# A change to a kernel

A Trainium2 kernel in Tile. Each change is traced through the code before it is run; then its result is given, and at the end why.

## The inputs

From the reference program:

~~~python
D_MODEL = 1024
BATCH = 1
SEQ = 512
DEPTH = 1
MEM_LEN = 256
HEAD_DIM = 64
N_MIXERS = 4
MIX_W = 256
Q_BLOCK = 128
NSA_HEADS = 4
NSA_KV_HEADS = 2
NSA_GROUP = NSA_HEADS // NSA_KV_HEADS
CMP_LEN = 32
CMP_STRIDE = 16
CMP_HID = 256
SEL_BLOCK = 64
SEL_TOPK = 8
WINDOW = 512
FORCE_SCORE = 1e4
SB_HEADS = 4
RNN_W = 256
RNN_BLOCKS = 4
RNN_BW = RNN_W // RNN_BLOCKS
CONV_W = 4
LRU_C = 8.0
MLA_HEADS = 4
MLA_Q_RANK = 192
MLA_KV_RANK = 128
MLA_NOPE = 64
MLA_ROPE = 32
MLA_V = 64
ROPE_THETA = 10000.0
X_HEADS = 4
X_HEAD_DIM = 128
N_GROUPS = 4
EXPERTS_PER_GROUP = 8
N_EXPERTS = N_GROUPS * EXPERTS_PER_GROUP
TOPK_IN_GROUP = 2
D_EXPERT = 512
EXPERT_CHUNK = 256
DN_ALPHA = (2.0 * DEPTH) ** 0.25
DN_BETA = (8.0 * DEPTH) ** -0.25
LN_EPS = 1e-5
RMS_EPS = 1e-6
IN_OFFSETS = tuple(int(o) for o in np.concatenate([[0], np.cumsum(IN_SPLITS)[:-1]]))
N_IN = sum(IN_SPLITS)
kernel_name = 'hybrid_nsa_sb_rglru_mla_hmoe_deepnorm'
~~~

The reference program's inputs, by name, type and shape:

~~~text
x: float32 [1, 512, 1024]
mem: float32 [1, 256, 1024]
w_in: float32 [1, 1024, 6764]
nsa_cmp_pos: float32 [1, 2, 32, 64]
nsa_cmp_w1: float32 [1, 2, 2048, 256]
nsa_cmp_w2: float32 [1, 2, 256, 64]
rnn_conv_w: float32 [1, 4, 256]
rnn_conv_b: float32 [1, 256]
rnn_ga_w: float32 [1, 4, 64, 64]
rnn_ga_b: float32 [1, 256]
rnn_gx_w: float32 [1, 4, 64, 64]
rnn_gx_b: float32 [1, 256]
rnn_lambda: float32 [1, 256]
mla_q_norm: float32 [1, 192]
mla_kv_norm: float32 [1, 128]
mla_w_uq: float32 [1, 192, 384]
mla_w_ukv: float32 [1, 128, 512]
w_branch: float32 [1, 4, 256, 1024]
w_out: float32 [1, 1024, 1024]
ln1_g: float32 [1, 1024]
ln1_b: float32 [1, 1024]
x_wq: float32 [1, 1024, 512]
x_wkv: float32 [1, 1024, 1024]
x_wo: float32 [1, 512, 1024]
ln2_g: float32 [1, 1024]
ln2_b: float32 [1, 1024]
moe_rg_w: float32 [1, 1024, 4]
moe_rg_b: float32 [1, 4]
moe_re_w: float32 [1, 1024, 32]
moe_re_b: float32 [1, 32]
moe_w_gu: float32 [1, 32, 1024, 1024]
moe_w_down: float32 [1, 32, 512, 1024]
ln3_g: float32 [1, 1024]
ln3_b: float32 [1, 1024]
~~~

## The kernel

This version passes the check below. Parts that the changes do not touch are left out, as marked.

~~~python
from contextlib import ExitStack
import numpy as np
import concourse.bass as bass
import concourse.bacc as bacc
import concourse.tile as tile
from concourse import mybir
from concourse.bass_utils import run_bass_kernel_spmd
F32 = mybir.dt.float32
F32R = mybir.dt.float32r
BF16 = mybir.dt.bfloat16
I32 = mybir.dt.int32
U32 = mybir.dt.uint32
AF = mybir.ActivationFunctionType
ALU = mybir.AluOpType
AX = mybir.AxisListType
PSUM = bass.MemoryType.PSUM
S = 512
D = 1024
NT = 4
NK = 8
E = 32
ALPHA = 2.0 ** 0.25
NEG = -1.0e30
SLOT = 64
SHARED = ((0, 0), (0, 1))
RW = 40
RING = 9, 2, 8, 10, 2
EARLY = 3
IN_BUFS = 23
S_BUFS = 8
SW = 520
BR_BUFS = 4
_W = (256, 128, 128, 128, 128, 128, 128, 12, 256, 256, 256, 256, 256, 192, 128, 32, 4096)
_O = np.concatenate([[0], np.cumsum(_W)[:-1]]).astype(int)
(O_AQ, O_AKC, O_AVC, O_AKS, O_AVS, O_AKW, O_AVW, O_AG, O_BQ, O_BK, O_BV, O_CX, O_CG, O_DCQ, O_DCKV,
 O_DKR, O_MG) = [int(o) for o in _O]
N_IN = int(sum(_W))
T_KC, T_VC, T_Q0, T_Q1, T_KS, T_KW, T_MIX, T_BQ0, T_BQ1, T_BK0, T_BK1, T_CKV, T_CQ, T_X0, T_X1, T_G0, T_G1 = range(17)
def _r(a, n):
    return np.arange(a, a + n)
_TILES = [
    _r(O_AKC, 128), _r(O_AVC, 128), _r(O_AQ, 128), _r(O_AQ + 128, 128), _r(O_AKS, 128), _r(O_AKW, 128),
    np.concatenate([_r(O_DCQ + 128, 64), _r(O_DKR, 32), _r(O_AG, 12), np.full(20, N_IN)]),
    _r(O_BQ, 128), _r(O_BQ + 128, 128), _r(O_BK, 128), _r(O_BK + 128, 128),
    _r(O_DCKV, 128), _r(O_DCQ, 128),
    _r(O_CX, 128), _r(O_CX + 128, 128), _r(O_CG, 128), _r(O_CG + 128, 128),
]
_C_IDENT = 0
_C_ALIBI = 128
_C_CAUSAL = _C_ALIBI + 512
_C_SB1 = _C_CAUSAL + 512
_C_SB0 = _C_SB1 + 128
_C_END = _C_SB0 + 128
_C_CMP = _C_END
_C_ROPE = _C_CMP + 512
_C_PERM = _C_ROPE + 512
_C_ALL = _C_PERM + 128
_M_IOTA = 0
_M_IDX = 0
_M_GRP = 256
_M_END = _M_GRP + 32
_M_TRI = _M_END
_M_ALL = _M_TRI + 128
_P_CONVW = 0
_P_CONVB = 8
_P_GAB = 10
_P_GXB = 12
_P_LAM = 14
_P_QN = 16
_P_KVN = 18
_P_POS = 19
_P_W2 = 51
_P_END = _P_W2 + 256
# ... lines 74 to 105 left out
def _ktiles(w, n):
    k, c = w.shape
    return np.ascontiguousarray(w.reshape(k // 128, 128, c // n, n).transpose(2, 1, 0, 3))
def _prep(inp):
# ... lines 110 to 151 left out
    w = np.zeros((128, 2, 2, 128), f)
    for o, n in enumerate(("rnn_ga_w", "rnn_gx_w")):
        for i in range(4):
            t, s = divmod(i, 2)
# ... lines 156 to 169 left out
def f32(ap):
    return ap.bitcast(F32)
class K:
    def __init__(self, tc, a, dbg=None):
        self.tc, self.nc, self.a, self.dbg = tc, tc.nc, a, dbg or {}
        self.n = 0
    def t(self, pool, shape, dt=F32, tag=None, bufs=None):
        self.n += 1
        kw = {} if bufs is None else {"bufs": bufs}
        return pool.tile(shape, dt, tag=tag, name=f"{tag}_{self.n}", **kw)
    def pool(self, st, name, bufs=1, **kw):
        return st.enter_context(self.tc.tile_pool(name=name, bufs=bufs, **kw))
    def dump(self, name, ap):
        if name in self.dbg:
            self.nc.sync.dma_start(self.dbg[name], ap)
    def raw(self, src, wp=None):
        t = self.t(wp or self.wp, [128, 1024], F32, "raw", 3)
        self.nc.sync.dma_start(t, src)
        return t
    def split(self, h, l, src):
        self.nc.scalar.activation(h, src, AF.Copy)
        self.nc.vector.tensor_tensor(l, src, f32(h), op=ALU.subtract)
    def wsplit(self, src, pool=False, r=None, wp=None):
        r = self.raw(src, wp) if r is None else r
        h = self.t(wp or self.wp, [128, 1024], F32R, "wh", 2 if wp is None else 3)
        l = self.t(wp or self.wp, [128, 1024], F32R, "wl", 2 if wp is None else 3)
        self.nc.scalar.activation(h, r, AF.Copy)
        (self.nc.gpsimd if pool else self.nc.vector).tensor_tensor(l, r, f32(h), op=ALU.subtract)
        return h, l
    def recip(self, t):
        for i in range(0, t.shape[1], 128):
            self.nc.vector.reciprocal(t[:, i:i + 128], t[:, i:i + 128])
    def mm(self, out, lhsT, rhs, start, stop):
        self.nc.tensor.matmul(out, lhsT, rhs, start=start, stop=stop, skip_group_check=True)
    def mm3(self, out, pairs, start=True, stop=True):
        n = len(pairs)
        for s in range(3):
            for i, (lh, ll, rh, rl) in enumerate(pairs):
                self.mm(out, ll if s == 2 else lh, rl if s == 1 else rh, start and s == 0 and i == 0,
                        stop and s == 2 and i == n - 1)
    def build(self):
        with ExitStack() as st:
            self.base = self.pool(st, "base")
            self.ident = self.t(self.base, [128, 128], F32, "ident")
            self.wp = self.pool(st, "wp")
            self.front()
            self.right = self.pool(st, "right", side="right")
            self.engines = {e.engine for e in (self.nc.tensor, self.nc.vector, self.nc.scalar)}
            with ExitStack() as order:
                self.mid(st, order)
                self.moe(st, order)
    def front(self):
        nc, a = self.nc, self.a
# ... lines 223 to 271 left out
    def cc(self, o, n):
        return self.cst[:, o - 128:o - 128 + n]
    def pp(self, o, n=1):
        return self.prm[:, o:o + n]
    def first_loads(self):
# ... lines 277 to 280 left out
        def weight(i, half):
            r, h, l = [z[:, 512 * half:512 * half + 512] for z in w[i]]
            nc.sync.dma_start(r, a["winf"][(T_KC, T_VC)[i]][:, 512 * half:512 * half + 512])
            nc.scalar.activation(h, r, AF.Copy)
            (nc.gpsimd if i else nc.vector).tensor_tensor(l, r, f32(h), op=ALU.subtract)
        def column(k):
            r = self.t(self.ip, [128, 512], F32, "in", IN_BUFS)
            nc.sync.dma_start(r, a["xT"][k])
            self.split(self.XH[:, k, :], self.XL[:, k, :], r)
# ... lines 290 to 296 left out
        weight(1, 1)
        for k in range(4, NK):
            column(k)
        return w, self.raw(a["winf"][T_Q0])
    def first_proj(self, w):
        ps = [self.t(self.ps, [128, 512], F32, "mm", 3) for _ in range(2)]
        for i in range(2):
            for k in range(NK):
                _, h, l = [z[:, 128 * k:128 * k + 128] for z in w[i]]
                for s, (x, y) in enumerate(((h, self.XH), (h, self.XL), (l, self.XH))):
                    self.mm(ps[i], x, y[:, k, :], k == 0 and s == 0, k == NK - 1 and s == 2)
        return ps
    def proj(self, t, r=None):
        h, l = self.wsplit(self.a["winf"][t], r=r)
        ps = self.t(self.ps, [128, 512], F32, "mm", 3)
        self.mm3(ps, [(h[:, 128 * k:128 * k + 128], l[:, 128 * k:128 * k + 128], self.XH[:, k, :], self.XL[:, k, :])
                      for k in range(NK)])
        return ps
    def copy_out(self, ps, tag=None, bufs=None):
        t = self.t(self.ip, [128, 512], F32, tag, bufs) if tag else self.t(self.fp, [128, SW], F32, "S", S_BUFS)[:, :512]
        self.nc.scalar.activation(t, ps, AF.Copy)
        return t
    def stack_q(self, ps, scales=(1.0, 1.0)):
        nc = self.nc
        out = []
        for i in range(2):
            own, oth = slice(64 * i, 64 * i + 64), slice(64 - 64 * i, 128 - 64 * i)
            s = self.t(self.ip, [128, 512], F32R, "in", IN_BUFS)
            nc.scalar.activation(s[own], ps[own], AF.Copy, scale=scales[i])
            nc.vector.scalar_tensor_tensor(s[oth], ps[own], scales[i], f32(s[own]), op0=ALU.mult, op1=ALU.subtract)
            out.append(s)
        return out
    def stack_k(self, ps):
        nc = self.nc
        out = []
        for i in range(2):
            own, oth = slice(64 * i, 64 * i + 64), slice(64 - 64 * i, 128 - 64 * i)
            kh = self.t(self.ip, [128, 512], F32R, "in", IN_BUFS)
            kl = self.t(self.ip, [128, 512], F32R, "in", IN_BUFS)
            nc.scalar.activation(kh[own], ps[own], AF.Copy)
            nc.vector.tensor_tensor(kl[own], ps[own], f32(kh[own]), op=ALU.subtract)
            nc.scalar.activation(kh[oth], f32(kh[own]), AF.Copy)
            nc.vector.tensor_copy(kl[oth], f32(kl[own]))
            out.append((kh, kl))
        return out
    def nsa_gates(self):
        nc = self.nc
        p = self.t(self.ps, [128, 512], F32, "t", 2)
        for q in range(NT):
            nc.tensor.transpose(p[:, 128 * q:128 * q + 128], self.tmix[:, 128 * q:128 * q + 128], self.ident)
        g = self.t(self.cp, [128, 4, 12], F32, "g12")
        nc.scalar.activation(g, p.rearrange("p (q c) -> p q c", c=128)[:, :, 96:108], AF.Tanh, scale=0.5)
        nc.vector.tensor_scalar(g, g, 0.5, 0.5, op0=ALU.mult, op1=ALU.add)
        self.g12 = g
    def values(self):
        acc = [self.t(self.ps, [128, 512], F32, "mm", 3) for _ in range(3)] + [self.t(self.ps, [128, 512], F32, "o", 1)]
        for c in range(4):
            h, l = self.wsplit(self.a["wv"][c])
            for q in range(NT):
                self.mm3(acc[q], [(self.XH[:, 2 * c + i, 128 * q:128 * q + 128], self.XL[:, 2 * c + i, 128 * q:128 * q + 128],
                                   h[:, 512 * i:512 * i + 512], l[:, 512 * i:512 * i + 512]) for i in range(2)],
                         start=c == 0, stop=c == 3)
        self.v = []
        for q in range(NT):
            t = self.t(self.ip, [128, 512], F32, "in", IN_BUFS)
            self.nc.scalar.activation(t, acc[q], AF.Copy)
            self.v.append(t)
    def gelu2(self, x, n):
        nc = self.nc
        s = self.stile()[:, :n]
        nc.scalar.activation(s, x, AF.Square)
        nc.vector.tensor_scalar(s, s, 0.044715, 1.0, op0=ALU.mult, op1=ALU.add)
        nc.vector.tensor_tensor(s, s, x, op=ALU.mult)
        nc.scalar.activation(s, s, AF.Tanh, scale=float(np.sqrt(2.0 / np.pi)))
        nc.vector.scalar_tensor_tensor(s, s, 1.0, x, op0=ALU.add, op1=ALU.mult)
        return s
    def stile(self):
        return self.t(self.fp, [128, SW], F32, "S", S_BUFS)
# ... lines 375 to 417 left out
        pt = self.t(self.ps, [128, 512], F32, "t", 2)
        for k in range(2):
            nc.tensor.transpose(pt[:, 128 * k:128 * k + 128], hid[:, 128 * k:128 * k + 128], self.ident)
        hT = self.stile()[:, :256].rearrange("p (k c) -> p k c", c=128)
# ... lines 422 to 463 left out
        pt = self.t(self.ps, [128, 512], F32, "t", 2)
# ... lines 465 to 486 left out
    def softmax(self, score, bias, scale, gate=None):
        nc, fp = self.nc, self.fp
        sm = self.t(fp, [128, 2, 4], F32, "sm", 4)
        tiles = []
# ... lines 491 to 507 left out
    def score64(self, qs, kh, kl):
        def f(q):
            n = max(256, 128 * (q + 1))
            ps = self.t(self.ps, [128, 512], F32, "s", 2)
            for i, k in enumerate((kh, kl)):
                self.mm(ps[:, :n], qs[:, 128 * q:128 * q + 128], k[:, :n], i == 0, i == 1)
            return ps
        return f
    def pv(self, o, half, pts, vcol, start, stop):
        for kt, p in pts:
            self.mm(o[64 * half:64 * half + 64, 128 * kt:512], self.v[kt][:, vcol:vcol + 64], p,
                    start and kt == 0, stop and kt == NT - 1)
    def branch(self, o):
        h = self.t(self.fp, [128, 512], F32R, "brh", BR_BUFS)
        l = self.t(self.fp, [128, 512], F32R, "brl", BR_BUFS)
        self.split(h, l, o)
        return h, l
# ... lines 525 to 538 left out
    def sb_proj(self):
        qs = self.stack_q(self.proj(T_BQ0)) + self.stack_q(self.proj(T_BQ1))
        ks = self.stack_k(self.proj(T_BK0)) + self.stack_k(self.proj(T_BK1))
        return qs, ks
# ... lines 543 to 573 left out
        nc, fp, ip, ps = self.nc, self.fp, self.ip, self.ps
# ... lines 575 to 660 left out
                def score(q, qh=qh, ql=ql, kh=khs[h], kl=kls[h]):
                    n = max(256, 128 * (q + 1))
                    sp = self.t(ps, [128, 512], F32, "s", 2)
                    tk = slice(128 * q, 128 * q + 128)
                    self.mm3(sp[:, :n], [(qh[0:96, tk], ql[0:96, tk], kh[0:96, :n], kl[0:96, :n])])
                    return sp
# ... lines 667 to 776 left out
    def mixed(self, mix):
        nc = self.nc
        self.XH = self.t(self.base, [128, 8, 512], F32R, "XH")
        self.XL = self.t(self.base, [128, 8, 512], F32R, "XL")
        for d in range(8):
            nc.scalar.activation(self.XH[:, d, :], mix[d], AF.Copy, scale=0.5)
            nc.vector.scalar_tensor_tensor(self.XL[:, d, :], mix[d], 0.5, f32(self.XH[:, d, :]), op0=ALU.mult, op1=ALU.subtract)
    def load_ln(self, pool, name, tag=None, bufs=None, queue=None):
        src = self.a[name]
        out = []
        for i in range(2):
            t = self.t(pool, [128, 1024], F32, tag[i] if tag else f"ln{i}", bufs)
            (queue or self.nc.gpsimd).dma_start(t, bass.AP(tensor=src.tensor, offset=src.offset + 1024 * i, ap=[[0, 128], [1, 1024]]))
            out.append(t)
        return out
    def residual(self, stat, q, ch, p, scale):
        z = self.xt[q][:, 512 * ch:512 * ch + 512]
        self.nc.vector.scalar_tensor_tensor(z, z, scale, p, op0=ALU.mult, op1=ALU.add, accum_out=stat[:, ch:ch + 1])
    def norm_whole(self, z, stat, scr):
        nc = self.nc
        c = lambda i: stat[:, i:i + 1]
        nc.vector.tensor_scalar(c(2), c(0), c(1), -1.0 / D, op0=ALU.add, op1=ALU.mult)
        nc.scalar.activation(scr, z, AF.Square, bias=c(2), accum_out=c(3))
        nc.vector.tensor_scalar(c(4), c(3), 1.0 / D, 1e-5, op0=ALU.mult, op1=ALU.add)
        nc.gpsimd.tensor_tensor(c(5), c(4), self.mhalf, op=ALU.pow)
    def norm_square(self, stat, q, ch, scr):
        c = lambda i: stat[:, i:i + 1]
        if ch == 0:
            self.nc.vector.tensor_scalar(c(8), c(0), -2.0 / D ** 1.5, None, op0=ALU.mult)
        cs = slice(512 * ch, 512 * ch + 512)
        self.nc.scalar.activation(scr, self.xt[q][:, cs], AF.Square, scale=D ** -0.5, bias=c(8), accum_out=c(3 + ch))
    def norm_stats(self, stat):
        nc = self.nc
        c = lambda i: stat[:, i:i + 1]
        nc.vector.tensor_tensor(c(9), c(1), c(0), op=ALU.subtract)
        nc.vector.tensor_scalar(c(2), c(0), c(1), -1.0 / D, op0=ALU.add, op1=ALU.mult)
        nc.vector.tensor_scalar(c(7), c(9), -1.0 / D ** 2, None, op0=ALU.mult)
        nc.vector.tensor_scalar(c(7), c(9), c(7), 1e-5, op0=ALU.mult, op1=ALU.add)
    def norm_rstd(self, stat):
        nc = self.nc
        c = lambda i: stat[:, i:i + 1]
        nc.vector.scalar_tensor_tensor(c(3), c(3), c(7), c(4), op0=ALU.add, op1=ALU.add)
        nc.gpsimd.tensor_tensor(c(5), c(3), self.mhalf, op=ALU.pow)
        nc.gpsimd.tensor_tensor(c(6), c(2), c(5), op=ALU.mult)
    def norm_apply(self, z, stat, gb):
        nc = self.nc
        c = lambda i: stat[:, i:i + 1]
        for h in range(2):
            cs = slice(512 * h, 512 * h + 512)
            nc.vector.scalar_tensor_tensor(z[:, cs], z[:, cs], c(2), gb[0][:, cs], op0=ALU.add, op1=ALU.mult)
            nc.vector.scalar_tensor_tensor(z[:, cs], z[:, cs], c(5), gb[1][:, cs], op0=ALU.mult, op1=ALU.add)
    def gains(self, ps, ch):
        out = []
        for i in range(2):
            p = self.t(ps, [128, 512], F32, "acc", 4)
            for k in range(4):
                r = NK * i + 4 * ch + k
                self.mm(p[:, 128 * k:128 * k + 128], self.gbt[:, r:r + 1].to_broadcast([128, 128]), self.ident, True, True)
            out.append(p)
        return out
    def rejoin(self):
        self.xt = [self.t(self.right, [128, 1024], F32, f"xt{q}", 1) for q in range(NT)]
        for cs in (slice(0, 512), slice(512, 1024)):
            for q in range(NT):
                self.nc.gpsimd.tensor_tensor(self.xt[q][:, cs], f32(self.XH[q][:, cs]), f32(self.XL[q][:, cs]), op=ALU.add)
    def regain(self, ch, gb):
        for q in range(NT):
            z = self.xt[q][:, 512 * ch:512 * ch + 512]
            self.nc.vector.tensor_tensor(z, z, gb[0], op=ALU.mult)
            self.nc.vector.tensor_tensor(z, z, gb[1], op=ALU.add)
    def mid(self, outer, order):
        nc, a = self.nc, self.a
        self.xt = []
# ... lines 850 to 857 left out
        self.m0 = self.right
        self.ops = self.pool(outer, "ops", space=PSUM)
        with ExitStack() as st:
# ... lines 861 to 870 left out
            XH, XL = self.XH, self.XL
# ... lines 872 to 910 left out
            TH = self.t(self.base, [128, 8, 512], F32R, "XH")
            TL = self.t(self.base, [128, 8, 512], F32R, "XL")
# ... lines 913 to 940 left out
            def run(g):
                for _ in g:
                    pass
# ... lines 944 to 998 left out
            def attend(f):
                po = self.t(ps, [128, 512], F32, "acc", 4)
                for m in range(2):
                    self.mm(po, vm[:, m, 128 * f:128 * f + 128], probs[f][m], m == 0, m == 1)
                self.split(oh[:, f, :], ol[:, f, :], po)
            acc, wide = {}, []
            def widen(k, pool):
                if k < 2:
                    h = self.t(self.wp, [128, 1024], F32R, "wh", 2)
                    l = self.t(self.wp, [128, 1024], F32R, "wl", 2)
                else:
                    h, l = base[:, 2 * k - 4, :], base[:, 2 * k - 3, :]
                nc.scalar.activation(h, raw[k], AF.Copy)
                (nc.gpsimd if pool else nc.vector).tensor_tensor(l, raw[k], f32(h), op=ALU.subtract)
                wide.append((h, l))
            def out(q, ch, ks, tag="acc"):
                tk, cs = slice(128 * q, 128 * q + 128), slice(512 * ch, 512 * ch + 512)
                if (q, ch) not in acc:
                    acc[q, ch] = self.t(ps, [128, 512], F32, tag, 4 if tag == "acc" else 2)
                for k in ks:
                    h, l = wide[k]
                    for s in range(3):
                        self.mm(acc[q, ch], (ol if s == 2 else oh)[:, k, tk], (l if s == 1 else h)[:, cs],
                                k == 0 and s == 0, k == 3 and s == 2)
            run(project(0))
            ws.append(self.wsplit(a["wq"][2]))
            run(project(1))
            ws.append(self.wsplit(a["wq"][3]))
            score(0)
            run(project(2))
# ... lines 1029 to 1033 left out
            g = project(3)
            next(g)
            attend(0)
            run(g)
# ... lines 1038 to 1062 left out
            def rest(q, ch):
                self.residual(stat[q], q, ch, acc[q, ch], ALPHA)
                square(q, ch)
            def square(q, ch):
                self.norm_square(stat[q], q, ch, self.t(mq, [128, 1024], BF16, "sq")[:, :512])
                if ch == 1:
                    self.norm_stats(stat[q])
            def turn_z(q, ch):
                if ch == 0:
                    zT[q] = self.t(mq, [128, 8, 128], F32, "zT", 2)
                p = self.t(ps, [128, 512], F32, "t", 2)
                for k in range(4):
                    kk = 4 * ch + k
                    nc.tensor.transpose(p[:, 128 * k:128 * k + 128], self.xt[q][:, 128 * kk:128 * kk + 128], self.ident)
                nc.scalar.activation(zT[q][:, 4 * ch:4 * ch + 4, :], p.rearrange("p (k c) -> p k c", c=128), AF.Copy)
            def logits(q, ks=range(NK)):
                if q not in pls:
                    pls[q] = pls[q - 1][:, 256:512] if q % 2 else self.t(ps, [128, 512], F32, "s", 2)
                for k in ks:
                    self.mm(pls[q][:, :RW], zT[q][:, k, :], rw[:, k, :], k == 0, k == NK - 1)
            def spread(q):
                z = self.xt[q]
                nc.scalar.activation(z, z, AF.Identity, scale=stat[q][:, 5:6], bias=stat[q][:, 6:7])
                nc.scalar.activation(self.XH[q], z, AF.Copy)
                for ch in range(2):
                    cs = slice(512 * ch, 512 * ch + 512)
                    nc.gpsimd.tensor_tensor(self.XL[q][:, cs], z[:, cs], f32(self.XH[q][:, cs]), op=ALU.subtract)
            def pick(q):
                return self.route(mq, q, pls[q][:, :RW], rb, stat[q])
            def choose(*g, n=99):
                while g and n:
                    g = [r for r in g if next(r, self) is None]
                    n -= 1
            hot = {}
            def mark(q):
                yield from self.place(mq, q, pls[q][:, 128:128 + E])
                hot[q] = yield from self.onehot_steps(q, self.sid[q], 256)
# ... lines 1100 to 1104 left out
            def layer(k):
                for t in late:
                    out(*t, [k])
# ... lines 1108 to 1129 left out
            one = mark(1)
            next(one)
            layer(2)
            two = pick(2)
# ... lines 1134 to 1136 left out
            rest(3, 0)
            self.residual(stat[3], 3, 1, acc[3, 1], ALPHA)
            self.blocks = [self.t(ps, [128, 2, 256], F32, "acc", 4) for _ in range(4)]
            self.collect(hot[0], 0, range(2))
            turn_z(3, 0)
            turn_z(3, 1)
            square(3, 1)
            choose(two, one)
            fin(3)
            logits(3, range(4))
            logits(3, range(4, 8))
            two = mark(2)
            next(two)
            self.collect(hot[1], 1, range(2))
            self.collect(hot[0], 0, range(2, 4))
# ... lines 1152 to 1155 left out
            three = mark(3)
            next(three)
            self.collect(hot[2], 2, range(2, 4))
            choose(three)
# ... lines 1160 to 1179 left out
    def router_weights(self, bw, mp, ps, rw, rb, gbt):
        nc = self.nc
        bw = bw[:, :8 * RW].rearrange("p (k c) -> p k c", c=RW)
        sw = self.t(mp, [128, 2, RW], F32, "sw")
        nc.vector.tensor_tensor(bw, rw, gbt[:, 8:16].unsqueeze(2).to_broadcast([128, 8, RW]), op=ALU.mult)
        nc.vector.tensor_tensor(rw, rw, gbt[:, 0:8].unsqueeze(2).to_broadcast([128, 8, RW]), op=ALU.mult)
        for i, w in enumerate((rw, bw)):
            nc.vector.tensor_reduce(sw[:, i], w.rearrange("p k c -> p c k"), axis=AX.X, op=ALU.add)
        p = self.t(ps, [128, 512], F32, "s", 2)
        self.mm(p[:, :2 * RW], self.ones, sw.rearrange("p a c -> p (a c)"), True, True)
        nc.vector.tensor_copy(rb[:, 0], p[:, 0:RW])
        nc.vector.tensor_tensor(rb[:, 1], rb[:, 1], p[:, RW:2 * RW], op=ALU.add)
# ... lines 1192 to 1244 left out
    def route_weights(self, mp, ps):
# ... lines 1246 to 1252 left out
        nc.vector.tensor_copy(self.cnt, sc[:, 0, 0:1])
        nc.vector.tensor_tensor(gl, gl, mx[:, :, 0, 0:1].to_broadcast([128, 4, 4]), op=ALU.subtract)
        nc.scalar.activation(gl, gl, AF.Exp)
        nc.vector.tensor_tensor(c(0), mx[:, :, 1, 1:2], mx[:, :, 1, 0:1], op=ALU.subtract)
        nc.scalar.activation(c(0), c(0), AF.Exp)
        nc.vector.tensor_reduce(sc[:, 1], gl, axis=AX.X, op=ALU.add)
# ... lines 1259 to 1261 left out
    def onehot_steps(self, q, rel, n):
        nc = self.nc
        oh = self.t(self.m0, [128, 256], F32R, f"oh{q}", 1)[:, :n]
        io = self.mc[:, _M_IOTA:_M_IOTA + n]
        t = self.t(self.m0, [128, 256], F32, "wt", 3)[:, :n]
        nc.vector.tensor_scalar(t, io, rel[:, 0:1], None, op0=ALU.is_equal)
        yield
        nc.vector.scalar_tensor_tensor(oh, io, rel[:, 1:2], t, op0=ALU.is_equal, op1=ALU.add)
        return oh
    def onehots(self, rel, n):
        steps = [self.onehot_steps(q, rel[q], n) for q in range(NT)]
        out = []
        for i in range(0, NT, 2):
            for g in steps[i:i + 2]:
                next(g)
            out += [self.last(g) for g in steps[i:i + 2]]
        return out
    def last(self, g):
        try:
            while True:
                next(g)
        except StopIteration as e:
            return e.value
    def weigh(self, rel, n):
        nc = self.nc
        io = self.mc[:, _M_IOTA:_M_IOTA + n]
        wo = [self.t(self.m0, [128, 256], F32, f"oh{q}", 1)[:, :n] for q in range(NT)]
        for q in range(NT):
            t = [self.t(self.m0, [128, 256], F32, "wt", 3)[:, :n] for _ in range(2)]
            for j in range(2):
                nc.vector.tensor_scalar(t[j], io, rel[q][:, j:j + 1], self.w[:, q, j:j + 1], op0=ALU.is_equal, op1=ALU.mult)
            nc.vector.tensor_tensor(wo[q], t[0], t[1], op=ALU.add)
        return wo
    def collect(self, oh, q, bs, blocks=None):
        for b in bs:
            p = (blocks or self.blocks)[b]
            for i in range(2):
                d = 2 * b + i
                for j, xs in enumerate((self.XH, self.XL)):
                    self.mm(p[:, i, :oh.shape[1]], xs[q][:, 128 * d:128 * d + 128], oh, q == 0 and i == 0 and j == 0, q == NT - 1 and j == 1)
    def deliver(self, p, b, dst):
        for k, t in enumerate(dst):
            w = t.shape[2]
            for d in (2 * b, 2 * b + 1):
                self.nc.scalar.activation(t[:, d, :], p[:, d - 2 * b, w * k:w * k + w], AF.Identity,
                                          scale=self.gbt[:, d:d + 1], bias=self.gbt[:, NK + d:NK + d + 1])
    def gather(self, ps, oh, dst, work=iter(())):
        for b in range(4):
            p = self.t(ps, [128, 2, 256], F32, "acc", 4)
            for q in range(NT):
                self.collect(oh[q], q, [b], {b: p})
            self.deliver(p, b, dst)
            next(work, None)
            next(work, None)
    def slots(self, mp, ps, wo, cols):
        nc = self.nc
        n = cols.stop - cols.start
        pt = self.t(ps, [128, 512], F32, "s", 2)
        for q in range(NT):
            nc.tensor.transpose(pt[:n, 128 * q:128 * q + 128], wo[q][:, cols], self.ident)
        ohT = self.t(mp, [128, 512], F32R, "ohT", 2)
        ws = self.t(mp, [128, 1], F32, "ws", 3)
        nc.scalar.activation(ohT[:n], pt[:n], AF.Copy, accum_out=ws[:n])
        nc.vector.tensor_scalar(ohT[:n], pt[:n], 0.0, None, op0=ALU.not_equal)
        return ohT, ws
    def combine(self, ps, rows, ohT, yh, yl, scale=1.0):
        for i in range(2 * NT):
            ch, q = divmod(i, NT)
            cs = slice(512 * ch, 512 * ch + 512)
            p = self.t(ps, [128, 512], F32, "s", 2)
            self.mm(p, ohT[:rows, 128 * q:128 * q + 128], yh[:rows, cs], True, False)
            self.mm(p, ohT[:rows, 128 * q:128 * q + 128], yl[:rows, cs], False, True)
            z = self.xt[q][:, cs]
            self.nc.vector.scalar_tensor_tensor(z, z, scale, p, op0=ALU.mult, op1=ALU.add)
            yield
    def halves(self, mp):
        t = self.t(mp, [128, 1024], F32, "hh", 1)
        return t[:, :512], t[:, 512:]
    def chunk(self, src):
        i = self.ci % self.ring_size
        self.ci += 1
        for ring, n in zip(self.rings, RING):
            if i < n:
                break
            i -= n
        t = f32(ring[i]) if isinstance(ring, list) else self.t(ring, [128, 1024], F32, "ring", n)
        self.nc.sync.dma_start(t, src)
        return t
    def load_first(self):
        a = self.a
        self.src = []
        for p in range(E // 2):
            self.src += [a["gu"][2 * p + i, k] for k in range(NK) for i in range(2)]
            self.src += [a["dn"][2 * p + i, k] for k in range(4) for i in range(2)]
        self.got, self.eaten, self.queue = {}, set(), []
        n = len(self.src)
        order = [*range(n - 32), *range(n - 24, n - 24 + 2 * EARLY), *range(n - 32, n - 24), *range(n - 24 + 2 * EARLY, n)]
        self.in_ring = [j for j in order if j not in self.once]
        first = self.in_ring[:self.ring_size]
        for j in first + [22, 23, 18, 19, 20, 21, 15]:
            if j in self.once:
                pool, tag = self.once[j]
                self.got[j] = self.t(pool, [128, 1024], F32, tag, 1)
                self.nc.sync.dma_start(self.got[j], self.src[j])
            else:
                self.got[j] = self.chunk(self.src[j])
    def eat(self, *js):
        self.eaten.update(js)
        while self.ci < len(self.in_ring) and self.in_ring[self.ci - self.ring_size] in self.eaten:
            j = self.in_ring[self.ci]
            self.got[j] = self.chunk(self.src[j])
    def hidden(self, pg, xg, p, k):
        js = [24 * p + 2 * k + i for i in range(2)]
        for ch in range(2):
            for i in (1, 0):
                self.mm(pg[ch][64 * i:64 * i + 64], xg[:, k, 64 * i:64 * i + 64],
                        self.got[js[i]][:, 512 * ch:512 * ch + 512], k == 0, k == NK - 1)
        self.eat(*js)
    def activate(self, mp, pg):
        h, hT = self.halves(mp)
        with self.tc.high_priority():
            self.nc.scalar.activation(h, pg[0], AF.Silu)
            self.nc.vector.tensor_tensor(h, h, pg[1], op=ALU.mult)
        return h, hT
    def turn(self, ps, h, hT):
        pt = self.t(ps, [128, 512], F32, "t", 2)
        with self.tc.high_priority():
            for k in range(4):
                self.nc.tensor.transpose(pt[:, 128 * k:128 * k + 128], h[:, 128 * k:128 * k + 128], self.ident)
            self.nc.scalar.activation(hT, pt, AF.Copy)
    def down(self, ps, hT, p):
        py = [self.t(ps, [128, 512], F32, "t", 2) for _ in range(2)]
        quarters = [y[:, 256 * i:256 * i + 256] for y in py for i in range(2)]
        for c in range(4):
            self.down_quarter(quarters, hT, p, c, (1, 0))
        return py
    def down_quarter(self, py, hT, p, c, experts):
        js = [24 * p + 16 + 2 * c + i for i in range(2)]
        for k in range(4):
            for i in experts:
                self.mm(py[c][64 * i:64 * i + 64], hT[:, 128 * k + 64 * i:128 * k + 64 * i + 64],
                        self.got[js[i]][:, 256 * k:256 * k + 256], k == 0, k == 3)
        self.eat(*[js[i] for i in experts])
    def scaled(self, py, ws):
        nc = self.nc
        yh = self.t(self.m2, [128, 1024], F32R, "yh", 1)
        yl = self.t(self.m2, [128, 1024], F32R, "yl", 1)
        for ch in range(2):
            cs = slice(512 * ch, 512 * ch + 512)
            nc.scalar.activation(yh[:, cs], py[ch], AF.Copy, scale=ws)
            nc.vector.scalar_tensor_tensor(yl[:, cs], py[ch], ws, f32(yh[:, cs]), op0=ALU.mult, op1=ALU.subtract)
        return yh, yl
    def finish(self, mp, ps, hT, p, ohT, ws):
        nc = self.nc
        py = [self.t(ps, [128, 512], F32, tag, 2)[:, :256] for tag in "ttss"]
        yh = self.t(self.m2, [128, 1024], F32R, "yh", 1)
        yl = self.t(self.m2, [128, 1024], F32R, "yl", 1)
        stat = self.t(mp, [128, 16, NT], F32, "stat")
        v = lambda i: stat[:, i]
        c = lambda i, q: stat[:, i, q:q + 1]
        acc = {}
        def scale(b):
            cs, y = slice(256 * b, 256 * b + 256), py[b]
            if b < 3:
                nc.scalar.activation(yh[:, cs], y, AF.Copy, scale=ws)
            else:
                nc.vector.tensor_scalar(yh[:, cs], y, ws, None, op0=ALU.mult)
            nc.vector.scalar_tensor_tensor(yl[:, cs], y, ws, f32(yh[:, cs]), op0=ALU.mult, op1=ALU.subtract)
        def spill(b):
            cs = slice(256 * b, 256 * b + 256)
            for q in range(NT):
                if q % 2 == 0:
                    t = self.t(ps, [128, 512], F32, "acc", 4)
                o = acc[b, q] = t[:, 256 * (q % 2):256 * (q % 2) + 256]
                for i, y in enumerate((yh, yl)):
                    self.mm(o, ohT[:, 128 * q:128 * q + 128], y[:, cs], i == 0, i == 1)
        def add(b):
            for q in range(NT):
                z = self.xt[q][:, 256 * b:256 * b + 256]
                nc.vector.scalar_tensor_tensor(z, z, 1.0, acc[b, q], op0=ALU.mult, op1=ALU.add, accum_out=c(b, q))
        def square(b):
            for q in range(NT):
                nc.scalar.activation(self.t(mp, [128, 2048], BF16, "hh", 1)[:, :256], self.xt[q][:, 256 * b:256 * b + 256], AF.Square,
                                     scale=D ** -0.5, bias=c(4, q), accum_out=c(5 + b, q))
        def tt(o, x, y, op):
            nc.vector.tensor_tensor(v(o), v(x), v(y), op=op)
        def down(b, *experts):
            self.down_quarter(py, hT, p, b, experts)
        down(0, 0, 1)
        scale(0)
        down(1, 0)
        spill(0)
        down(1, 1)
        scale(1)
        add(0)
        nc.vector.tensor_scalar(v(4), v(0), -4.0 / D ** 1.5, None, op0=ALU.mult)
        down(2, 0)
        spill(1)
        down(2, 1)
        scale(2)
        square(0)
        add(1)
        square(1)
        tt(9, 0, 1, ALU.add)
        down(3, 0)
        down(3, 1)
        scale(3)
        spill(2)
        add(2)
        square(2)
        tt(9, 9, 2, ALU.add)
        nc.vector.scalar_tensor_tensor(v(5), v(5), 1e-5, v(6), op0=ALU.add, op1=ALU.add)
        spill(3)
        gb = self.load_ln(mp, "ln3", ("xg", "xg"), 2, nc.sync)
        add(3)
        square(3)
        tt(9, 9, 3, ALU.add)
        nc.vector.tensor_scalar(v(9), v(9), -1.0 / D, None, op0=ALU.mult)
        tt(5, 5, 7, ALU.add)
        halves = [(q, h) for q in range(NT) for h in range(2) if (h, q) not in SHARED]
        def part(q, h):
            cs = slice(512 * h, 512 * h + 512)
            return self.xt[q][:, cs], gb[0][:, cs], gb[1][:, cs], self.a["out"][128 * q:128 * q + 128, cs]
        def centre(q, h):
            z, g, _, _ = part(q, h)
            nc.vector.scalar_tensor_tensor(z, z, c(9, q), g, op0=ALU.add, op1=ALU.mult)
        centre(*halves[0])
        nc.vector.scalar_tensor_tensor(v(10), v(4), -D ** 0.5, v(9), op0=ALU.mult, op1=ALU.add)
        centre(*halves[1])
        nc.vector.scalar_tensor_tensor(v(10), v(10), -1.0, v(10), op0=ALU.mult, op1=ALU.mult)
        tt(5, 5, 8, ALU.add)
        tt(5, 5, 10, ALU.add)
        nc.gpsimd.tensor_tensor(v(11), v(5), self.mhalf.to_broadcast([128, NT]), op=ALU.pow)
        nc.gpsimd.tensor_tensor(v(12), v(9), v(11), op=ALU.mult)
        for t in halves[2:]:
            centre(*t)
        for h, q in SHARED:
            z, g, b, o = part(q, h)
            nc.scalar.activation(z, z, AF.Identity, scale=c(11, q), bias=c(12, q))
            nc.gpsimd.tensor_tensor(z, z, g, op=ALU.mult)
            nc.gpsimd.tensor_tensor(z, z, b, op=ALU.add)
            nc.scalar.dma_start(o, z)
        for t in halves:
            z, _, b, o = part(*t)
            nc.vector.scalar_tensor_tensor(z, z, c(11, t[0]), b, op0=ALU.mult, op1=ALU.add)
            nc.sync.dma_start(o, z)
    def overflow(self, m1, mp, ps):
        nc, tc, a = self.nc, self.tc, self.a
        most = nc.values_load(self.cnt[0:1, 0:1], min_val=0, max_val=S)
        with tc.If(most > SLOT):
            off = self.t(mp, [128, 1], F32, "off")
            eid = self.t(mp, [128, 1], F32, "eid")
            nc.vector.memset(off, 0.0)
            with tc.For_i(SLOT, most, SLOT):
                nc.vector.tensor_scalar(off, off, float(SLOT), None, op0=ALU.add)
                nc.vector.memset(eid, 0.0)
                with tc.For_i(0, E, 1) as e:
                    self.overflow_expert(m1, mp, ps, off, eid, a["gu"][bass.ds(e, 1)], a["dn"][bass.ds(e, 1)])
                    nc.vector.tensor_scalar(eid, eid, 1.0, None, op0=ALU.add)
    def overflow_expert(self, m1, mp, ps, off, eid, gu, dn):
        nc = self.nc
        rel = [self.t(mp, [128, 2], F32, f"rel{q}", 2) for q in range(NT)]
        for q in range(NT):
            nc.vector.tensor_scalar(rel[q], self.eidx[q], eid, -1.0e6, op0=ALU.is_equal, op1=ALU.mult)
            nc.vector.scalar_tensor_tensor(rel[q], self.rk[q], off, rel[q], op0=ALU.subtract, op1=ALU.add)
            nc.vector.tensor_scalar(rel[q], rel[q], 1.0e6, None, op0=ALU.add)
        oh = self.onehots(rel, SLOT)
        xg = self.t(mp, [128, 8, 128], F32, "xg", 2)[:, :, :SLOT]
        self.gather(ps, oh, [xg])
        wo = self.weigh(rel, SLOT)
        ohT, ws = self.slots(m1, ps, wo, slice(0, SLOT))
        def stream(src, n, width, parts):
            for c in range(n):
                w = self.t(self.m2, [128, 1024], F32, ("yh", "yl")[c % 2], 1)
                nc.gpsimd.dma_start(w, src[0, c])
                for i in range(1024 // width):
                    out, lhs, start, stop = parts(c, i)
                    self.mm(out[:SLOT], lhs, w[:, width * i:width * i + width], start, stop)
        pg = [self.t(ps, [128, 512], F32, "acc", 4) for _ in range(2)]
        stream(gu, NK, 512, lambda c, i: (pg[i], xg[:, c, :], c == 0, c == NK - 1))
        h, hT = self.halves(mp)
        nc.scalar.activation(h[:SLOT], pg[0][:SLOT], AF.Silu)
        nc.vector.tensor_tensor(h[:SLOT], h[:SLOT], pg[1][:SLOT], op=ALU.mult)
        pt = self.t(ps, [128, 512], F32, "s", 2)
        for k in range(4):
            nc.tensor.transpose(pt[:, SLOT * k:SLOT * k + SLOT], h[:SLOT, 128 * k:128 * k + 128], self.ident[:SLOT, :SLOT])
        nc.scalar.activation(hT[:, :4 * SLOT], pt[:, :4 * SLOT], AF.Copy)
        py = [self.t(ps, [128, 512], F32, "t", 2) for _ in range(2)]
        stream(dn, 4, 256, lambda c, k: (py[c // 2][:, 256 * (c % 2):256 * (c % 2) + 256], hT[:, SLOT * k:SLOT * k + SLOT], k == 0, k == 3))
        yh = self.t(self.m2, [128, 1024], F32R, "yh", 1)
        yl = self.t(self.m2, [128, 1024], F32R, "yl", 1)
        for ch in range(2):
            cs = slice(512 * ch, 512 * ch + 512)
            nc.scalar.activation(yh[:SLOT, cs], py[ch][:SLOT], AF.Copy, scale=ws[:SLOT])
            nc.vector.scalar_tensor_tensor(yl[:SLOT, cs], py[ch][:SLOT], ws[:SLOT], f32(yh[:SLOT, cs]), op0=ALU.mult, op1=ALU.subtract)
        for _ in self.combine(ps, SLOT, ohT, yh, yl):
            pass
    def moe(self, st, order):
        nc, ps = self.nc, self.ops
        self.ci = 0
        pool = lambda name: self.pool(st, name, reuse_waits="tile")
        rings = [pool("ringC"), pool("ringD")]
        self.m2 = pool("moe2")
        mp = m1 = pool("moe1")
        self.rings = [self.ringA, self.ringB, self.wide] + [[self.t(r, [128, 1024], F32, f"ring{i}") for i in range(n)] for r, n in zip(rings, RING[3:])]
        self.ring_size = sum(RING)
        self.once = {15: (mp, "hh"), 22: (self.m2, "yh"), 23: (self.m2, "yl")}
        self.once.update({18 + q: (self.right, f"xt{q}") for q in range(NT)})
        n = E // 2
        def prep(qd):
            if qd:
                nc.vector.tensor_scalar(self.sids, self.sids, -256.0, None, op0=ALU.add)
            return self.onehots(self.sid, 256)
        def fetch(oh, work):
            xg = [self.t(mp, [128, 8, 128], F32, "xg", 2) for _ in range(2)]
            self.gather(ps, oh, xg, work)
            return xg
        def slots(b):
            return self.slots(m1, ps, wo, slice(128 * b, 128 * b + 128))
        loads = ExitStack()
        loads.enter_context(self.tc.manual_schedule(engines={nc.sync.engine}))
        self.load_first()
        xgs = [self.t(mp, [128, 8, 128], F32, "xg", 2) for _ in range(2)]
        for b in range(4):
            self.deliver(self.blocks[b], b, xgs)
        done = None
        for p in range(n):
            work = iter(()) if done is None else self.combine(ps, 128, *done, scale=ALPHA if p == 1 else 1.0)
            if p == n // 2 - 1:
                ohT, ws = slots(p % 2)
                for _ in work:
                    pass
                self.overflow(m1, mp, ps)
            if p < n - 1:
                pg = [self.t(ps, [128, 512], F32, "acc" if p else "t", 4 if p else 2) for _ in range(2)]
            for k in range(EARLY if p == n - 1 else 0, NK):
                self.hidden(pg, xgs[p % 2], p, k)
                if 0 < p < n - 1 and k == 3 and p != n // 2 - 1:
                    ohT, ws = slots(p % 2)
                if p % 2 and p + 1 < n and k == 3:
                    oh = prep((p + 1) // 2)
                if k >= 2 and p > 1:
                    next(work, None)
                if p == n - 1:
                    next(work, None)
                    next(work, None)
            h, hT = self.activate(mp, pg)
            if p < 2:
                gb = self.gains(ps, p)
            else:
                next(work, None)
            self.turn(ps, h, hT)
            if p == 1:
                self.regain(1, gb)
                next(work)
                next(work)
                py = self.down(ps, hT, p)
            if p == 0:
                self.route_weights(m1, ps)
                wo = self.weigh(self.sid, 256)
            if p % 2 and p + 1 < n:
                xgs = fetch(oh, work)
            for _ in work:
                pass
            if p % 2 and p + 1 < n:
                wo = self.weigh(self.sid, 256)
            if p == n - 1:
                self.finish(mp, ps, hT, p, ohT, ws)
                break
            if p == n - 2:
                pg = [self.t(ps, [128, 512], F32, "acc", 4) for _ in range(2)]
                for k in range(EARLY):
                    self.hidden(pg, xgs[1], p + 1, k)
                nxt = slots(1)
            if p != 1:
                py = self.down(ps, hT, p)
            if p == 0:
                ohT, ws = slots(0)
            done = (ohT, *self.scaled(py, ws))
            if p == n - 2:
                ohT, ws = nxt
            if p == 0:
                self.rejoin()
                self.regain(0, gb)
        loads.close()
        order.close()
_IN = ("cst", "mcst", "x", "xT", "winf", "wv", "wing", "wbr", "wout", "wq", "wk", "wxv", "memT", "wxo", "ln1", "ln2", "ln3",
       "rw", "rb", "gbt", "gu", "dn", "w1", "prm", "wsm")
def kernel(**inputs):
    arrays = _prep(inputs)
    nc = bacc.Bacc("TRN2", target_bir_lowering=False, num_devices=1)
    a = {n: nc.dram_tensor(n, arrays[n].shape, F32, kind="ExternalInput").ap() for n in _IN}
    a["out"] = nc.dram_tensor("out", (S, D), F32, kind="ExternalOutput").ap()
    with tile.TileContext(nc, schedule_with_timeline_sim=True) as tc:
        K(tc, a).build()
    r = run_bass_kernel_spmd(nc, [arrays], core_ids=[0])
    return r.results[0]["out"].reshape(1, S, D)
~~~

## The check

Each version is built for the chip and then run in the instruction-level simulator with its race detector on. The run must end, and the outputs must be finite and agree with the reference within bounds. A version can fail by a data race, a semaphore race, a deadlock, NaN or inf, wrong values, a read of memory that it has not written, or a refusal by the build. The simulator fills memory that was never written with NaN and refuses most reads of bytes that still belong to an earlier tile. Tile gives a tile its slot at its first write; tiles of one tag take their slots in the order in which the code first writes them, while other ready work may be reordered; a deadlock over slots is found when the kernel is built.

## Change 1, to the kernel above

~~~diff
--- before.py
+++ after.py
@@ -25,7 +25,6 @@
 SHARED = ((0, 0), (0, 1))
 RW = 40
 RING = 9, 2, 8, 10, 2
-EARLY = 3
 IN_BUFS = 23
 S_BUFS = 8
 SW = 520
@@ -1355,7 +1354,9 @@
             self.src += [a["dn"][2 * p + i, k] for k in range(4) for i in range(2)]
         self.got, self.eaten, self.queue = {}, set(), []
         n = len(self.src)
-        order = [*range(n - 32), *range(n - 24, n - 24 + 2 * EARLY), *range(n - 32, n - 24), *range(n - 24 + 2 * EARLY, n)]
+        order = [*range(n - 32), *range(n - 24, n - 8)]
+        for c in range(4):
+            order += [i + 2 * c + e for i in (n - 32, n - 8) for e in range(2)]
         self.in_ring = [j for j in order if j not in self.once]
         first = self.in_ring[:self.ring_size]
         for j in first + [22, 23, 18, 19, 20, 21, 15]:
@@ -1377,8 +1378,11 @@
                 self.mm(pg[ch][64 * i:64 * i + 64], xg[:, k, 64 * i:64 * i + 64],
                         self.got[js[i]][:, 512 * ch:512 * ch + 512], k == 0, k == NK - 1)
         self.eat(*js)
-    def activate(self, mp, pg):
-        h, hT = self.halves(mp)
+    def activate(self, mp, pg, h=None):
+        if h is None:
+            h, hT = self.halves(mp)
+        else:
+            hT = [self.t(self.m0, [128, 256], F32, f"oh{i}", 1) for i in range(2)]
         with self.tc.high_priority():
             self.nc.scalar.activation(h, pg[0], AF.Silu)
             self.nc.vector.tensor_tensor(h, h, pg[1], op=ALU.mult)
@@ -1388,7 +1392,11 @@
         with self.tc.high_priority():
             for k in range(4):
                 self.nc.tensor.transpose(pt[:, 128 * k:128 * k + 128], h[:, 128 * k:128 * k + 128], self.ident)
-            self.nc.scalar.activation(hT, pt, AF.Copy)
+            if isinstance(hT, list):
+                for i, t in enumerate(hT):
+                    self.nc.scalar.activation(t, pt[:, 256 * i:256 * i + 256], AF.Copy)
+            else:
+                self.nc.scalar.activation(hT, pt, AF.Copy)
     def down(self, ps, hT, p):
         py = [self.t(ps, [128, 512], F32, "t", 2) for _ in range(2)]
         quarters = [y[:, 256 * i:256 * i + 256] for y in py for i in range(2)]
@@ -1399,7 +1407,8 @@
         js = [24 * p + 16 + 2 * c + i for i in range(2)]
         for k in range(4):
             for i in experts:
-                self.mm(py[c][64 * i:64 * i + 64], hT[:, 128 * k + 64 * i:128 * k + 64 * i + 64],
+                t = hT[k // 2][:, 128 * (k % 2):] if isinstance(hT, list) else hT[:, 128 * k:]
+                self.mm(py[c][64 * i:64 * i + 64], t[:, 64 * i:64 * i + 64],
                         self.got[js[i]][:, 256 * k:256 * k + 256], k == 0, k == 3)
         self.eat(*[js[i] for i in experts])
     def scaled(self, py, ws):
@@ -1411,67 +1420,56 @@
             nc.scalar.activation(yh[:, cs], py[ch], AF.Copy, scale=ws)
             nc.vector.scalar_tensor_tensor(yl[:, cs], py[ch], ws, f32(yh[:, cs]), op0=ALU.mult, op1=ALU.subtract)
         return yh, yl
-    def finish(self, mp, ps, hT, p, ohT, ws):
-        nc = self.nc
-        py = [self.t(ps, [128, 512], F32, tag, 2)[:, :256] for tag in "ttss"]
-        yh = self.t(self.m2, [128, 1024], F32R, "yh", 1)
-        yl = self.t(self.m2, [128, 1024], F32R, "yl", 1)
+    def finish(self, mp, ps, last):
+        nc = self.nc
+        y = [self.t(self.m2, [128, 2, 2, 256], F32R, tag, 1) for tag in ("yh", "yl")]
         stat = self.t(mp, [128, 16, NT], F32, "stat")
         v = lambda i: stat[:, i]
         c = lambda i, q: stat[:, i, q:q + 1]
-        acc = {}
-        def scale(b):
-            cs, y = slice(256 * b, 256 * b + 256), py[b]
-            if b < 3:
-                nc.scalar.activation(yh[:, cs], y, AF.Copy, scale=ws)
-            else:
-                nc.vector.tensor_scalar(yh[:, cs], y, ws, None, op0=ALU.mult)
-            nc.vector.scalar_tensor_tensor(yl[:, cs], y, ws, f32(yh[:, cs]), op0=ALU.mult, op1=ALU.subtract)
-        def spill(b):
-            cs = slice(256 * b, 256 * b + 256)
+        py, acc = {}, {}
+        def down(b, j, *experts):
+            if (b, j) not in py:
+                py[b, j] = self.t(ps, [128, 512], F32, "ts"[j], 2)[:, :256]
+            self.down_quarter({b: py[b, j]}, last[j][1], last[j][0], b, experts)
+        def scale(b, j):
+            ws, o = last[j][3], y[b % 2][:, j]
+            nc.scalar.activation(o[:, 0], py[b, j], AF.Copy, scale=ws)
+            nc.vector.scalar_tensor_tensor(o[:, 1], py[b, j], ws, f32(o[:, 0]), op0=ALU.mult, op1=ALU.subtract)
+        def spill(b, j):
             for q in range(NT):
-                if q % 2 == 0:
+                if j == 0 and q % 2 == 0:
                     t = self.t(ps, [128, 512], F32, "acc", 4)
-                o = acc[b, q] = t[:, 256 * (q % 2):256 * (q % 2) + 256]
-                for i, y in enumerate((yh, yl)):
-                    self.mm(o, ohT[:, 128 * q:128 * q + 128], y[:, cs], i == 0, i == 1)
+                    acc[b, q], acc[b, q + 1] = t[:, :256], t[:, 256:]
+                for i in range(2):
+                    self.mm(acc[b, q], last[j][2][:, 128 * q:128 * q + 128], y[b % 2][:, j, i], j == 0 and i == 0 and q % 2 == 0, j == 1 and i == 1)
         def add(b):
             for q in range(NT):
                 z = self.xt[q][:, 256 * b:256 * b + 256]
                 nc.vector.scalar_tensor_tensor(z, z, 1.0, acc[b, q], op0=ALU.mult, op1=ALU.add, accum_out=c(b, q))
         def square(b):
             for q in range(NT):
-                nc.scalar.activation(self.t(mp, [128, 2048], BF16, "hh", 1)[:, :256], self.xt[q][:, 256 * b:256 * b + 256], AF.Square,
+                nc.scalar.activation(self.t(self.m0, [128, 256], F32, "wt", 3), self.xt[q][:, 256 * b:256 * b + 256], AF.Square,
                                      scale=D ** -0.5, bias=c(4, q), accum_out=c(5 + b, q))
         def tt(o, x, y, op):
             nc.vector.tensor_tensor(v(o), v(x), v(y), op=op)
-        def down(b, *experts):
-            self.down_quarter(py, hT, p, b, experts)
-        down(0, 0, 1)
-        scale(0)
-        down(1, 0)
-        spill(0)
-        down(1, 1)
-        scale(1)
-        add(0)
-        nc.vector.tensor_scalar(v(4), v(0), -4.0 / D ** 1.5, None, op0=ALU.mult)
-        down(2, 0)
-        spill(1)
-        down(2, 1)
-        scale(2)
-        square(0)
-        add(1)
-        square(1)
-        tt(9, 0, 1, ALU.add)
-        down(3, 0)
-        down(3, 1)
-        scale(3)
-        spill(2)
-        add(2)
-        square(2)
-        tt(9, 9, 2, ALU.add)
-        nc.vector.scalar_tensor_tensor(v(5), v(5), 1e-5, v(6), op0=ALU.add, op1=ALU.add)
-        spill(3)
+        for b in range(4):
+            down(b, 0, 0, 1)
+            scale(b, 0)
+            if b:
+                spill(b - 1, 1)
+                add(b - 1)
+                if b == 1:
+                    nc.vector.tensor_scalar(v(4), v(0), -4.0 / D ** 1.5, None, op0=ALU.mult)
+                else:
+                    tt(9, 0 if b == 2 else 9, b - 1, ALU.add)
+                square(b - 1)
+                if b == 3:
+                    nc.vector.scalar_tensor_tensor(v(5), v(5), 1e-5, v(6), op0=ALU.add, op1=ALU.add)
+            down(b, 1, 0)
+            spill(b, 0)
+            down(b, 1, 1)
+            scale(b, 1)
+        spill(3, 1)
         gb = self.load_ln(mp, "ln3", ("xg", "xg"), 2, nc.sync)
         add(3)
         square(3)
@@ -1592,20 +1590,16 @@
                 for _ in work:
                     pass
                 self.overflow(m1, mp, ps)
-            if p < n - 1:
-                pg = [self.t(ps, [128, 512], F32, "acc" if p else "t", 4 if p else 2) for _ in range(2)]
-            for k in range(EARLY if p == n - 1 else 0, NK):
+            pg = [self.t(ps, [128, 512], F32, "acc" if p else "t", 4 if p else 2) for _ in range(2)]
+            for k in range(NK):
                 self.hidden(pg, xgs[p % 2], p, k)
-                if 0 < p < n - 1 and k == 3 and p != n // 2 - 1:
+                if p and k == 3 and p != n // 2 - 1:
                     ohT, ws = slots(p % 2)
                 if p % 2 and p + 1 < n and k == 3:
                     oh = prep((p + 1) // 2)
                 if k >= 2 and p > 1:
                     next(work, None)
-                if p == n - 1:
-                    next(work, None)
-                    next(work, None)
-            h, hT = self.activate(mp, pg)
+            h, hT = self.activate(mp, pg, h if p == n - 1 else None)
             if p < 2:
                 gb = self.gains(ps, p)
             else:
@@ -1625,21 +1619,17 @@
                 pass
             if p % 2 and p + 1 < n:
                 wo = self.weigh(self.sid, 256)
+            if p == n - 2:
+                last = [(p, hT, ohT, ws)]
+                continue
             if p == n - 1:
-                self.finish(mp, ps, hT, p, ohT, ws)
+                self.finish(mp, ps, [*last, (p, hT, ohT, ws)])
                 break
-            if p == n - 2:
-                pg = [self.t(ps, [128, 512], F32, "acc", 4) for _ in range(2)]
-                for k in range(EARLY):
-                    self.hidden(pg, xgs[1], p + 1, k)
-                nxt = slots(1)
             if p != 1:
                 py = self.down(ps, hT, p)
             if p == 0:
                 ohT, ws = slots(0)
             done = (ohT, *self.scaled(py, ws))
-            if p == n - 2:
-                ohT, ws = nxt
             if p == 0:
                 self.rejoin()
                 self.regain(0, gb)
~~~

### Trace

**Step 1. The hunks.**
- `EARLY` goes.
- `load_first`: the tail of `order` now puts pair 15's up-projections before both down-projection groups, then alternates the two groups.
- `activate`: an optional `h`; `hT` becomes two tiles, `m0` tags `oh0`, `oh1`.
- `turn`: two copies of 256 columns when `hT` is a list.
- `down_quarter`: picks the tile by `k // 2`.
- `finish`: takes `last`, two pairs. `yh`/`yl` tiles become [128,2,2,256], PSUM tags `t`, `s`, `acc`, scratch `wt`.
- `moe`, upper part: `pg` and all eight `hidden` calls at p = 15 too; `slots(1)` at k == 3 of p = 15; `activate` gets the old `h`.
- `moe`, lower part: at p = n − 2 it stores `last` and does `continue`; the old `EARLY`/`nxt` block goes.

**Step 2. Load order.** Are loads issued in the order they are eaten? With n = 384, `range(n - 32)` is 0..351, `range(n - 24, n - 8)` is 360..375, then c = 0 gives 352, 353, 376, 377 and c = 3 gives 358, 359, 382, 383. Together 352 + 16 + 16 = 384, each once. `finish` eats `down(b, 0, 0, 1)` (352+2b, 353+2b), then 376+2b and 377+2b. The orders agree. `eat` issues a load when the one `ring_size` = 31 earlier is eaten, so the last 31 are issued by the time the first of the final 32 has gone. This closes.

**Step 3. The shared `h`.** At p = 14 `halves` gives one `hh` tile: h is columns 0..511, hT 512..1023. At p = 15 `activate(mp, pg, h ...)` rewrites columns 0..511 after `turn`'s transposes of p = 14, which Tile orders as write after read. The hT half stays for `finish`, and `square` no longer takes `hh`. No new tile of the tag evicts it.

**Step 4. `oh0`/`oh1` for the new hT.** The last holder is `wo`, from `weigh` at p = 13, read by `slots(0)` at p = 14 and `slots(1)` at p = 15, k == 3. The new tiles are first written in `turn` of p = 15, later in the code. `t = hT[k // 2][:, 128 * (k % 2):]`: k = 3 reads tile 1, columns 128..255, as copied from `pt` 384..511. The indices are right.

**Step 5. PSUM flags in `spill`.** Two q share one bank. For q = 0, j = 0, i = 0 the start clears the bank's bits; q = 0, i = 1 adds; q = 1, i = 0 has no start. The Trainium skill's PSUM page says a matmul without `first_mm` overwrites where the bit is clear and adds where set, so q = 1 overwrites, then adds; the j = 1 trip adds to both. No second start touches that bank. `down` starts once for each 64-partition half, in different quadrants. Sound.

**Step 6. `y` buffers and shapes.** `y[b % 2][:, j]` is [128,2,256]; o[:, 0] and o[:, 1] are 256 wide as the `py` slices are. For b = 2 the tile of b = 0 is rewritten after `spill(0, 1)`, which stands in trip b = 1. `v(5)` and `v(6)` are written by `square(0)` and `square(1)` before the combine at b == 3. Every accumulator column is written before its read.

**Step 7. What does `work` hold at p = 15?** At p = 13 the loop reaches `done = (ohT, *self.scaled(py, ws))`. At p = 14 `work = ... self.combine(ps, 128, *done, ...)` is over pair 13; six `next` calls at k = 2..7, one after `activate`, and `for _ in work: pass` use all eight steps. Then `last = [...]` and `continue` leave before the `done =` line. Nothing clears `done`. At p = 15 the top line makes a new generator over the same pair-13 tuple. `if k >= 2 and p > 1: next(work, None)` starts it at k = 2. So pair 13 would be added twice into `self.xt`: finite, but wrong. The question is whether the program gets that far.

**Step 8. Slots of `ohT` at p = 15.** The tag has 2 slots, `self.t(mp, [128, 512], F32R, "ohT", 2)`. Pair 13 holds one; pair 14, kept in `last` for `finish`, the other. At p = 15, k == 3, `slots(1)` first writes a third tile. It needs pair 13's slot, but that tile's accesses now include the combine steps at k = 3..7 and afterwards, later in the code than this write. Its release depends on all its accessors.

**Step 9. Can those accessors run first?** `self.engines` names tensor, vector and scalar, and the `order` stack handed to `mid` is closed only at the end of `moe`; the line that enters a context on it is left out. `loads` with `manual_schedule(engines={nc.sync.engine})` has the same form. If the three engines keep code order:
- PE: transposes into `pt` (tag `s`), combine step 1 into the other `s` slot, then step 2 needs an `s` slot.
- ScalarE: `activation(ohT[:n], pt[:n], ...)` awaits the `ohT` slot, so `pt` is not freed.
- VectorE: `tensor_scalar(ohT[:n], pt[:n], ...)` waits behind it, and combine step 1's add stands behind that, so the second `s` slot is not freed.
PE cannot issue step 2, so pair 13's `ohT` is never released. A cycle closes.

If instead ready work may overtake on all three engines, the combine steps drain through the one remaining `s` slot, `ohT` is released, and step 7's double addition reaches the output.

**Step 10. Remaining places.** `yh`/`yl` of pair 13 are held until `finish`, whose first `scale` comes after all of `work`; no second cycle there. `wt` has 3 slots, and its writers are short. `pg` at p = 15 takes two of four `acc` banks, freed by `activate` before `spill`.

**Step 11. Weighing.** The stale `done` after `continue` is certain on every schedule, so a pass is not to be expected. It has two consequences: the slot cycle over `ohT` with `s`, met at build time if the three engines keep code order, and otherwise a doubled pair 13. The `order` stack over the named engines favours the cycle, which would come first. The forecast is a deadlock over slots, with wrong values as second choice.

Verdict before the run: it deadlocks (chance of passing: 3 in 100).

### Result

The version deadlocked.

~~~text
DeadlockException: Deadlock detected!
Tile xg_1803_9210 (needed by I-9211, InstDMACopy from kernel.py::788) is waiting for a slot of tag 'xg' of pool 'moe1' (bufs=2); all of that tag's slots are held by xg_1713_8652, xg_1802_9208.
Tile ohT_1759_8946 (needed by I-8948, InstActivation from kernel.py::1323) is waiting for a slot of tag 'ohT' of pool 'moe1' (bufs=2); all of that tag's slots are held by ohT_1686_8565, ohT_1739_8848.
Tile s_1762_8958 (needed by I-8959, InstMatmult from kernel.py::202) is waiting for a slot of tag 's' of pool 'ops' (bufs=2); all of that tag's slots are held by s_1758_8941, s_1761_8950.
If the tiles on a line above must be live at the same time, raise bufs= for their tag or give some of them another tag.
  line 1645, in kernel: with tile.TileContext(nc, schedule_with_timeline_sim=True) as tc:
~~~

## Trying a fix

Steps 7 to 9 found it. `ohT_1759_8946` is `slots(1)`'s third tile, awaited by activation I-8948; `ohT_1686_8565` and `ohT_1739_8848` hold both slots. `s_1762_8958` and I-8959 are the stale combine. The `continue` needs `done` cleared there, which stops both the wait and the doubled addition.

~~~diff
--- before.py
+++ after.py
@@ -1622,4 +1622,5 @@
             if p == n - 2:
                 last = [(p, hT, ohT, ws)]
+                done = None
                 continue
             if p == n - 1:
~~~

With `done` empty, p = 15 gets `iter(())`; pair 13's `ohT`, `yh` and `yl` end with the eight combine steps of p = 14. Two `ohT` tiles then fit two slots, and pairs 14 and 15 are added only in `finish`. The `xg` wait should clear once pair 15's `hidden` calls run. The risk left is a fault in `finish`, which the deadlock kept from running; its `acc`, `t`, `s` and buffer orders count out, so a pass is likely. Chance of passing: 90 in 100.

The patched version passed the check.

The pass confirms that with `done` cleared the build completes, the `xg` wait clears as well, and `finish` runs correctly over pairs 14 and 15; it does not show separately that the doubled addition was real, and the patched version was not run on a chip. The patch cures the fault for the check, adds no wait and gives up no part of the change. "`slots(1)`'s third tile" should read: the third `ohT` tile wanted at once.

## Why change 1 failed

The deciding rule is from Tile's slot rule and the message: a slot is released only after all the tile's accessors, and combine steps issued later in the code still count among them. A third slot for `ohT` would leave the second addition of pair 13 in place. Before the change, p = n - 2 reached `done = (ohT, *self.scaled(py, ws))`, so the last trip combined pair 14, and only pair 14's tile and the one from `nxt = slots(1)` had to live together.

On a chip. The build stops while the instructions are being ordered, so no program exists and nothing reaches a chip.

The trace in hindsight. The forecast was right. Steps 7 to 9 decided it. Step 9 misnumbers the combine steps: step 1 is issued at k = 2, before the transposes into `pt`, so it is step 2 that takes the other `s` slot and whose add stands behind the `tensor_scalar`, and step 3 that is refused; the cycle is the same. Step 9 rested on the left-out line that would enter a context on `order`, and hedged between keeping code order and overtaking; the deadlock settles that the combine steps did not drain first, while the engine order behind it stays likely. Step 10 missed the `xg` line in the message, which follows from the blocked work. The doubled addition of pair 13 was never run alone; the patched version lacks it, since `done` is `None` there.

To carry over. When a loop trip gains an early `continue`, check each variable that the skipped lines used to renew: a stale tile handle reused on the next trip extends that tile's life and can repeat its work, and a slot more would cure only the first of these.
